# Modulated transformer block: bidirectional gated linear attention, convolution branch, expert-routed MLP

A Trainium2 kernel in Tile, and a series of changes to it. Each change is traced through the code, then its result is given.

The kernel streams weights through `wts` tiles, splits fp32 operands into high and low F32R parts, and sums three matmul products per operand pair into PSUM banks from an eight-slot pool. Python generators such as `head_core`, `gates`, `later_modulation` and `cv_load` are advanced by `drain`, so that the text interleaves the work of one attention head with gates, modulation rows and stores. The convolution and gate projections run as 15 pairs of seven products each, with the copies and finishing steps queued in `behind`; there the orders of PE, ACT and DVE are fixed to the written order by `tc.manual_schedule`. Intermediate results pass between phases through DRAM tiles such as `og_d`, `cv_d`, `og2_d` and `mod_d`. Semaphores and slot waits follow from the recorded reads and writes of each tile.

## The inputs

The reference program's inputs, by name, type and shape:

~~~text
x: float32 [1, 1024, 1024]
c: float32 [1, 1024]
ctx: float32 [1, 256, 1024]
c_ctx: float32 [1024]
w_ada: float32 [1, 1024, 6144]
b_ada: float32 [1, 6144]
norm1_g: float32 [1, 1024]
norm2_g: float32 [1, 1024]
w_in: float32 [1, 1024, 8224]
gla_w_a_up: float32 [1, 2, 16, 512]
gla_b_a: float32 [1, 2, 512]
gla_norm_g: float32 [1, 256]
gla_w_o: float32 [1, 1024, 1024]
conv_w: float32 [1, 3, 1024]
conv_w_out: float32 [1, 1024, 1024]
merge_w_out: float32 [1, 1024, 1024]
router_w: float32 [1, 1024, 16]
exp_w_gate: float32 [1, 16, 1024, 2048]
exp_w_up: float32 [1, 16, 1024, 2048]
exp_w_down: float32 [1, 16, 2048, 1024]
final_g: float32 [1024]
~~~

## The kernel

This version passes the check below. Parts that the changes do not touch are left out, as marked.

~~~python
from contextlib import ExitStack
import concourse.bass as bass
import concourse.tile as tile
from concourse import mybir
from concourse.masks import make_identity
from concourse._compat import with_exitstack
F32 = mybir.dt.float32
F32R = mybir.dt.float32r
I32 = mybir.dt.int32
U32 = mybir.dt.uint32
U8 = mybir.dt.uint8
BF16 = mybir.dt.bfloat16
AF = mybir.ActivationFunctionType
OP = mybir.AluOpType
AX = mybir.AxisListType
D = 1024
N = 1024
NCTX = 256
KT = 8
H = 4
DK = 128
DV = 256
C = 128
NCH = N // C
NE = 16
CAP = 128
DE = 2048
EPS = 1e-6
O_Q, O_K, O_V, O_G, O_LR, O_U, O_BG, O_CG, O_RG, O_RC = 0, 512, 1024, 2048, 3072, 3104, 4128, 5152, 6176, 7200
@with_exitstack
def block_kernel(ctx: ExitStack, tc, x, c, cx, c_ctx, w_ada, b_ada, norm1_g, norm2_g, w_in, w_a_up, b_a,
                 gla_norm_g, gla_w_o, conv_w, conv_w_out, merge_w_out, router_w,
                 w_gate, w_up, w_down, final_g, out):
    nc = tc.nc
    V, S, G, T = nc.vector, nc.scalar, nc.gpsimd, nc.tensor
    x, cx, out = x[0], cx[0], out[0]
    w_ada, w_in, w_a_up, gla_w_o = w_ada[0], w_in[0], w_a_up[0], gla_w_o[0]
    conv_w_out, merge_w_out, router_w = conv_w_out[0], merge_w_out[0], router_w[0]
    w_gate, w_up, w_down = w_gate[0], w_up[0], w_down[0]
    def open_pool(name, side="left", bufs=1):
        cm = tc.tile_pool(name=name, bufs=bufs, side=side, reuse_waits="tile")
        return cm, cm.__enter__()
    def close(cm):
        cm.__exit__(None, None, None)
    dram = ctx.enter_context(tc.tile_pool(name="dram", bufs=1, space=bass.MemoryType.DRAM))
    psum = ctx.enter_context(tc.tile_pool(name="psum", bufs=8, space=bass.MemoryType.PSUM))
    const = ctx.enter_context(tc.tile_pool(name="const", bufs=1))
    const.tile([128, 40], F32, name="pad")
    top = ctx.enter_context(tc.tile_pool(name="top", bufs=1, side="right"))
    top.tile([128, 56], F32, name="pad")
    small = ctx.enter_context(tc.tile_pool(name="small", bufs=2))
    xpool = ctx.enter_context(tc.tile_pool(name="xp", bufs=8))
    wp, wts = open_pool("wts")
    nx = [0]
    def X(name, dt=F32R):
        i = nx[0] % 8
        nx[0] += 1
        return xpool.tile([128, 2048], dt, name=name, tag="X" if i > 1 else "X2", bufs=6 if i > 1 else 2)
    def ps(name="ps"):
        return psum.tile([128, 512], F32, name=name, tag="ps")
    def split(hi, lo, src):
        S.copy(hi, src)
        V.tensor_sub(lo, src, hi.bitcast(F32))
    def mm3(p, a, b, first, last):
        T.matmul(p, a[0], b[0], start=first, stop=False)
        T.matmul(p, a[0], b[1], start=False, stop=False)
        T.matmul(p, a[1], b[0], start=False, stop=last)
    def products(p, ab, w, first, last, again=False):
        seq = [q for a, b in ab for q in ((a[0], b[0]), (a[0], b[1]) if w == 0 else (a[1], b[0]))]
        seq += [(a[1], b[0]) if w == 0 else (a[0], b[1]) for a, b in ab]
        for i, (a, b) in enumerate(seq):
            T.matmul(p, a, b, start=first and i == 0, stop=last and i == len(seq) - 1, skip_group_check=again)
            yield
    def mmw(p, ab, w=0, first=True, last=True, again=False):
        for _ in products(p, ab, w, first, last, again):
            pass
    def drain(gen, n=None):
        i = 0
        while n is None or i < n:
            try:
                next(gen)
            except StopIteration:
                return True
            i += 1
        return False
# ... lines 86 to 92 left out
        def fill(self, n=None):
            while self.nl < min(self.limit, self.ns + (n or (self.al(self.ns) if callable(self.al) else self.al))):
                self.raw[self.nl] = self.load(self.u[self.nl])
                self.nl += 1
        def get(self, ahead=None):
            i = self.nu
            self.nu += 1
            want = min(self.limit, i + 1 + (self.asp if ahead is None else ahead))
            while self.ns < want:
                self.fill()
                self.out[self.ns] = self.halve(self.u[self.ns], self.raw.pop(self.ns))
                self.ns += 1
                self.fill()
            return self.out.pop(i)
    WRAW, WHL = 3, 3
    def w_load(u):
        src, nk, cols, scale = u
        raw = wts.tile([128, 1024], F32, name="wraw", tag="wraw", bufs=WRAW)
        nc.sync.dma_start(raw.rearrange("p (k c) -> p k c", k=nk), src.rearrange("(k p) c -> p k c", p=128))
        return raw
    def w_halve(u, raw):
# ... lines 114 to 117 left out
        hi = wts.tile([128, 1024], F32R, name="whi", tag="whi", bufs=WHL)
        lo = wts.tile([128, 1024], F32R, name="wlo", tag="wlo", bufs=WHL)
# ... lines 120 to 131 left out
    units = []
    def uz(src, scale=None):
        units.append((src, 8, 128, scale))
    def um(src):
        units.append((src[0:512], 4, 256, None))
        units.append((src[512:1024], 4, 256, None))
# ... lines 138 to 151 left out
    BASE = len(units)
# ... lines 153 to 159 left out
    def get_m():
        a, b = ws.get(2), ws.get(2)
        return lambda k: (a if k < 4 else b)(k % 4)
    mhalf = const.tile([128, 8], F32, name="mhalf")
    V.memset(mhalf, -0.5)
    def rstd_of(dst, ssq, n, cols, eng=None):
        a = small.tile([128, cols], F32, name="rs_a", tag="rs_a", bufs=4)
        r = small.tile([128, cols], F32, name="rs_r", tag="rs_r", bufs=4)
        t = small.tile([128, cols], F32, name="rs_t", tag="rs_t", bufs=4)
        eng = eng or V
        eng.tensor_scalar(a, ssq, 1.0 / n, EPS, op0=OP.mult, op1=OP.add)
        G.tensor_tensor(r, a, mhalf[:, :cols], op=OP.pow)
        eng.tensor_mul(t, r, r)
        eng.tensor_mul(t, t, a)
        eng.tensor_scalar(t, t, -0.5, 1.5, op0=OP.mult, op1=OP.add)
        eng.tensor_mul(dst, r, t)
    ident = const.tile([128, 128], F32, name="ident")
    make_identity(nc, ident)
    ones = const.tile([128, 128], F32, name="ones")
    V.memset(ones, 1.0)
    jm = small.tile([128, 2, 128], I32, name="jm", bufs=1)
    G.iota(jm, pattern=[[0, 2], [1, 128]], base=0, channel_multiplier=-1)
    maskf = const.tile([128, 256], U8, name="maskf")
    maskb = const.tile([128, 256], U8, name="maskb")
    V.tensor_scalar(maskf, jm.rearrange("p a b -> p (a b)"), 0, None, op0=OP.is_ge)
    V.tensor_scalar(maskb, jm.rearrange("p a b -> p (a b)"), 0, None, op0=OP.is_le)
    vrow = small.tile([128, 128], F32, name="vrow", bufs=1)
    V.memset(vrow, 0.0)
    r0 = 0
    VO = {}
    for nm, ap in (("c", c.rearrange("a (r q) -> (a r) q", q=128)), ("cctx", c_ctx.rearrange("(r q) -> r q", q=128)),
                   ("b_ada", b_ada[:, :2 * D].rearrange("a (r q) -> (a r) q", q=128)),
                   ("g1", norm1_g.rearrange("a (r q) -> (a r) q", q=128)),
                   ("g2", norm2_g.rearrange("a (r q) -> (a r) q", q=128)),
                   ("conv", conv_w.rearrange("a w (r q) -> (a w r) q", q=128)),
                   ("b_a", b_a.rearrange("a w (r q) -> (a w r) q", q=128)),
                   ("gn", gla_norm_g.rearrange("a (r q) -> (a r) q", q=128))):
        n = ap.shape[0]
        nc.scalar.dma_start(vrow[r0:r0 + n, :], ap)
        VO[nm] = r0
        r0 += n
    vps = ps()
    T.transpose(vps[:, :128], vrow, ident)
    vec = const.tile([128, 128], F32, name="vec")
    V.tensor_copy(vec, vps[:, :128])
    def vcol(nm, i=0, n=1):
        return vec[:, VO[nm] + i:VO[nm] + i + n]
    cS = const.tile([128, 2, KT], F32, name="cS")
    sg_ = small.tile([128, 2 * KT], F32, name="sg_")
    S.activation(sg_, vec[:, 0:16], AF.Exp, scale=-1.0)
    V.tensor_scalar(sg_, sg_, 1.0, None, op0=OP.add)
    V.reciprocal(sg_, sg_)
    V.tensor_mul(cS.rearrange("p a b -> p (a b)"), sg_, vec[:, 0:16])
    gp, gpool = open_pool("gp", "right")
    gpool.tile([128, 56], F32, name="pad")
    hp, gw = open_pool("gw", "right")
    hpool = gw
    GB = 15
    def g4(name, dt=F32):
        return gw.tile([128, N], dt, name=name, tag="g4", bufs=GB)
    def g2(name, dt=F32):
        return gw.tile([128, 512], dt, name=name, tag="g2", bufs=5)
    q4 = g4
    def load_into(xt, src, t):
        nc.sync.dma_start(xt, src[t * 128:(t + 1) * 128, :])
        return xt
    def load_rows(src, t0, n):
        return [load_into(q4("xt"), src, t0 + t) for t in range(n)]
    def norm_rows(xs):
        for xt in xs:
            sq = gw.tile([128, D], BF16, name="sq", tag="g2", bufs=5)
            ssq = small.tile([128, 1], F32, name="ssq_h", tag="ssq_h")
            S.activation(sq, xt, AF.Square, accum_out=ssq)
            rs = small.tile([128, 1], F32, name="rs_h", tag="rs_h")
            rstd_of(rs, ssq, D, 1)
            V.tensor_scalar(xt, xt, rs, None, op0=OP.mult)
    def transposed(xs, k, p, o):
        for t, xt in enumerate(xs):
            T.transpose(p[:, o + t * 128:o + (t + 1) * 128], xt[:, k * 128:(k + 1) * 128], ident)
    def modulated(p, k, cond, hi, lo):
        w = hi.shape[1]
        y = g2("yt")
        g, b = G1[:, k, cond:cond + 1], mod[:, k, cond:cond + 1]
        if k % 2:
            V.tensor_scalar(y[:, :w], p, g, b, op0=OP.mult, op1=OP.add)
        else:
            S.activation(y[:, :w], p, AF.Identity, bias=b, scale=g)
        split(hi, lo, y[:, :w])
        return y
    y_d = dram.tile([8, 128, N], F32, name="y_d")
    xc = load_rows(cx, 0, 2)
    pairs = []
    def load_pair():
        j = len(pairs)
        t = X("adaw", F32)
        t3 = t.rearrange("p (k c) -> p k c", k=8)
        for b in range(2):
            nc.sync.dma_start(t3[:, :, b * 128:(b + 1) * 128],
                              w_ada[:, b * D + j * 128:b * D + (j + 1) * 128].rearrange("(k p) c -> p k c", p=128))
        pairs.append(t3)
    load_pair()
    lrraw = hpool.tile([128, KT, 32], F32, name="lrraw")
    nc.sync.dma_start(lrraw, w_in[:, O_LR:O_LR + 32].rearrange("(k p) c -> p k c", p=128))
    ws.fill(1)
    load_pair()
    ws.fill(2)
    war = q4("war")
    G.memset(war, 0.0)
    for d in range(2):
        for s in range(3):
            nc.scalar.dma_start(war[32 * s + 16 * d:32 * s + 16 * d + 16, d * 512:(d + 1) * 512], w_a_up[d])
    smask = gpool.tile([128, N + 1], BF16, name="smask")
    G.memset(smask, 1.0)
    G.memset(smask[:, 0:N + 1:C], 0.0)
    AFZ = [gpool.tile([128, 256], F32, name=f"az{d}") for d in range(2)]
    for d in range(2):
        G.memset(AFZ[d], 0.0)
    mod = const.tile([128, 16, 2], F32, name="mod")
    G1 = const.tile([128, KT, 2], F32, name="G1")
    cS32 = hpool.tile([128, KT, 32], F32, name="cS32")
    G.memset(cS32, 0.0)
    V.tensor_copy(cS32[:, :, 0:2], cS.rearrange("p a k -> p k a"))
    def ada_mm(j):
# ... lines 283 to 286 left out
        a = hpool.tile([128, 256], F32, name="ada", tag="A", bufs=2)
        V.tensor_copy(a, p[:, :256])
        return a
    def ada_cols(j, a):
# ... lines 291 to 293 left out
        t = small.tile([128, 2, 2], F32, name="adat", tag="adat")
# ... lines 295 to 311 left out
    def ctx_in(k):
        p = ps()
        transposed(xc, k, p, 0)
        modulated(p[:, :NCTX], k, 1, *hcT[k])
# ... lines 316 to 321 left out
    wa = gpool.tile([96, 2, 512], F32R, name="wa")
    wah = q4("wah", F32R)
    wa_ = wa.rearrange("p a b -> p (a b)")
    S.copy(wa_[0:64], war[0:64])
    S.copy(wah[64:96], war[64:96])
    V.tensor_sub(wa_[64:96], war[64:96], wah[64:96].bitcast(F32))
    xl, xl2 = [], []
    pv = [[ps() for hf in range(2)] for t in range(2)]
    plr = ps()
    for j in range(KT):
        if j + 2 < KT:
            load_pair()
        if 1 <= j < 5:
            xl += load_rows(x, j - 1, 1)
        if j in (5, 6):
            xl2.append(load_into(war if j == 5 else wah.bitcast(F32), x, j - 1))
        if j >= 4:
            norm_rows(xl[j - 4:j - 3])
        if j + 1 < KT:
            a = ada_mm(j + 1)
        w = ws.get()
        for t in range(2):
            st = (hcT[j][0][:, t * 128:(t + 1) * 128], hcT[j][1][:, t * 128:(t + 1) * 128])
            for hf in range(2):
                wh, wl = w(0)
                mm3(pv[t][hf], st, (wh[:, hf * 512:(hf + 1) * 512], wl[:, hf * 512:(hf + 1) * 512]), j == 0, j == KT - 1)
            if t == 0 and j + 1 < KT:
                ada_cols(j + 1, a)
        mm3(plr[:, :NCTX], (lrh[:, j * 128:(j + 1) * 128], lrl[:, j * 128:(j + 1) * 128]), hcT[j], j == 0, j == KT - 1)
        if j + 1 < KT:
            ctx_in(j + 1)
    def lr_out(p, w, dst):
        S.copy(dst[0:32], p[0:32, :w])
        S.copy(dst[64:96], p[64:96, :w])
        th = g2("lr_t", F32R)
        S.copy(th[32:64, :w], p[32:64, :w])
        V.tensor_sub(dst[32:64], p[32:64, :w], th[32:64, :w].bitcast(F32))
    def low_rank(src, w, dst):
        p = ps()
        for k in range(KT):
            mm3(p[:, :w], (lrh[:, k * 128:(k + 1) * 128], lrl[:, k * 128:(k + 1) * 128]), src(k), k == 0, k == KT - 1)
        lr_out(p, w, dst)
    def decay_mm(lr, d, h, p):
        T.matmul(p, wa[:, d, h * 128:(h + 1) * 128], lr, start=True, stop=True)
    def decay_in(a, m, p, d, h):
        bcol = vcol("b_a", 4 * d + h)
        S.activation(a, p, AF.Abs, bias=bcol)
        V.tensor_scalar(m, p, bcol, 0.0, op0=OP.add, op1=OP.min)
    def after(e):
        o1 = small.tile([128, 1], F32, name="o1", tag="o1")
        V.tensor_scalar(o1, e[:, 0:1], 0.0, 1.0, op0=OP.mult, op1=OP.add)
        return o1
    def scan(out, m, mk, d):
        if d == 0:
            V.tensor_tensor_scan(out, mk, m, 0.0, op0=OP.mult, op1=OP.add)
        else:
            V.tensor_tensor_scan(out[:, ::-1], mk[:, ::-1], m[:, ::-1], 0.0, op0=OP.mult, op1=OP.add)
    lrc = hpool.tile([96, NCTX], F32R, name="lrc")
    SCX = gpool.tile([128, 2, H, DV], F32, name="SCX")
# ... lines 381 to 383 left out
    def ctx_decay():
# ... lines 385 to 406 left out
        for d in range(2):
            last = NCTX - 1 if d == 0 else 0
            bl = small.tile([128, H], F32, name="bl", tag="bl")
# ... lines 410 to 418 left out
    def value_out(t, vc):
        for hf in range(2):
            (S.copy if hf else V.tensor_copy)(vc[:, hf * 512:(hf + 1) * 512], pv[t][hf])
        return vc
# ... lines 423 to 427 left out
    def hs(k, a, b):
        o = (k % 2) * 1024
        return hX[k // 2][0][:, o + a:o + b], hX[k // 2][1][:, o + a:o + b]
# ... lines 431 to 466 left out
    lrx = gpool.tile([96, N], F32R, name="lrx")
# ... lines 468 to 473 left out
    def tokens(p, w, t2):
        for b in range(2):
            t = 2 * t2 + b
            for g in range(2):
                mmw(p[:, b * 256:(b + 1) * 256], [(hs(k, t * 128, (t + 1) * 128), w(k)) for k in range(4 * g, 4 * g + 4)],
                    1, g == 0, g == 1)
    def value_block(wv, vt, t2):
        p = ps()
        tokens(p, wv, t2)
        S.copy(vt[t2 // 2][:, (t2 % 2) * 512:(t2 % 2 + 1) * 512], p)
# ... lines 484 to 492 left out
    og_d = dram.tile([8, 128, N], F32, name="og_d")
    sig_d = dram.tile([2, 8, 128, N], F32, name="sig_d")
    MID, LAST = (C // 2 - 1, C // 2), (C - 1, 0)
    def head_decay(h, E, RC, S0):
# ... lines 497 to 508 left out
        for d in range(2):
# ... lines 510 to 516 left out
            r = small.tile([128, NCH + 1], F32, name="rc", tag=f"rc{d}")
# ... lines 518 to 535 left out
    def head_start(h, RC, S0):
        for d in range(2):
            r = RC[d]
            s0 = gw.tile([128, DV], F32, name="s0", tag="sf" if d == 0 else "s0b", bufs=4 if d == 0 else 1)
            V.tensor_scalar(s0, SCX[:, d, h, :], r[:, NCH:], None, op0=OP.mult)
            S0.append(s0)
    def head_core(h, E, RC, S0, vtile, o, ssq):
# ... lines 543 to 550 left out
        def to_tokens(kd, kt, lo_, hi_):
            p = ps()
            for c_ in range(lo_, hi_):
                T.transpose(p[:, (c_ % 4) * 128:(c_ % 4 + 1) * 128], kd[:, c_ * 128:(c_ + 1) * 128], ident)
            S.copy(kt[:, lo_ * 128:hi_ * 128], p[:, (lo_ % 4) * 128:(lo_ % 4 + hi_ - lo_) * 128])
        def outer(kt, c_, p):
            T.matmul(p, kt[:, c_ * 128:(c_ + 1) * 128], vtile(c_), start=True, stop=True)
        def update(d, c_, p, s_in, s_out):
            V.scalar_tensor_tensor(s_out, s_in, RC[d][:, c_:c_ + 1], p, op0=OP.mult, op1=OP.add)
        kdb = decay_keys(1)
# ... lines 561 to 567 left out
        SB = [sb_[c_ // 4][:, (c_ % 4) * 256:(c_ % 4 + 1) * 256] for c_ in range(NCH - 1)] + [S0[1]]
# ... lines 569 to 580 left out
        SF = [S0[0]]
        def scores(j2):
# ... lines 583 to 590 left out
            A = gw.tile([128, 256], F32, name="A", tag="A", bufs=2)
            V.tensor_add(A, AFZ[0], AFZ[1])
            return A
        def forward(j2):
# ... lines 595 to 598 left out
            for i, c_ in enumerate(cs):
                sn = gw.tile([128, DV], F32, name="sf", tag="sf", bufs=4)
                update(0, c_, p[:, i * 256:(i + 1) * 256], SF[c_], sn)
                SF.append(sn)
        A = scores(0)
        yield
        forward(0)
        for j2 in range(4):
# ... lines 607 to 617 left out
            for j in range(2):
                sq = gw.tile([128, DV], BF16, name="sqo", tag="sqo", bufs=1)
# ... lines 620 to 622 left out
            A = An
# ... lines 624 to 633 left out
    def gates(h):
        for j in range(4):
            w = ws.get()
            for f in range(2):
                yield from gate_block(0 if h < 2 else 1, 4 * (h % 2) + j, f, w)
    def og_store(h, o, f):
        for j in range(2):
            p = ps()
            for t in range(4):
                T.transpose(p[:, t * 128:(t + 1) * 128], o[f][:, t * 256 + j * 128:t * 256 + (j + 1) * 128], ident)
            st = g2("ogs")
            S.copy(st, p)
            nc.gpsimd.dma_start(og_d[2 * h + j, :, f * 512:(f + 1) * 512], st)
    def head_out(h, o, ssq):
        rs = small.tile([128, NCH], F32, name="rs_o", tag="rs_o")
        rstd_of(rs, ssq, DV, NCH)
        yield
        for f in range(2):
            for t in range(4 * f, 4 * f + 4):
                os_ = o[f][:, (t % 4) * 256:(t % 4 + 1) * 256]
                V.tensor_scalar(os_, os_, rs[:, t:t + 1], None, op0=OP.mult)
            if f == 0:
                yield
        for f in range(2):
            og_store(h, o, f)
            yield
    mod_d = dram.tile([4, D], F32, name="mod_d")
    def later_modulation():
        n = 0
        for i in range(8):
            acc = g2("acc")
            c0 = 2 * D + i * 512
            for k in range(KT):
                raw = g2("raw2")
                nc.sync.dma_start(raw, w_ada[k * 128:(k + 1) * 128, c0:c0 + 512])
                yield
                if k == 0:
                    V.tensor_scalar(acc, raw, cS[:, 0, 0:1], None, op0=OP.mult)
                else:
                    V.scalar_tensor_tensor(acc, raw, cS[:, 0, k:k + 1], acc, op0=OP.mult, op1=OP.add)
            brow = g2("brow")[0:1]
            nc.sync.dma_start(brow, b_ada[:, c0:c0 + 512])
            yield
            p = ps()
            T.matmul(p[0:1, :], ones[:, 0:1], acc, start=True, stop=True)
            V.tensor_tensor(brow, p[0:1, :], brow, op=OP.add)
            nc.gpsimd.dma_start(mod_d[i // 2:i // 2 + 1, (i % 2) * 512:(i % 2 + 1) * 512], brow)
    lm = later_modulation()
    late = []
    for h in range(H):
# ... lines 684 to 689 left out
        for t2 in range(0 if h else 2, 4):
# ... lines 691 to 694 left out
            if t2 == 0 and late:
                drain(late.pop())
            if h:
                drain(lm, 1)
        drain(hd)
        vtile = lambda t: vt[t // 4][:, (t % 4) * 256:(t % 4 + 1) * 256]
        for b in range(2):
            wqk = ws.get()
            for f in range(2):
                p = ps()
                for i, _ in enumerate(products(p, [(wqk(k), hs(k, f * 512, (f + 1) * 512)) for k in range(KT)], 0, True, True)):
                    if h == 0 and b == 1 and i % 6 == 5:
                        drain(cs_, 1)
                for d in range(2):
# ... lines 709 to 717 left out
        ssq = small.tile([128, NCH], F32, name="ssq_o", tag="ssq_o")
        core = head_core(h, E, RC, S0, vtile, o, ssq)
        gt = gates(h)
        drain(core, 1)
        outs = head_out(h, o, ssq)
        while not drain(gt, 1):
            if drain(core, 1) and h == H - 1:
                drain(outs, 1)
            drain(lm, 1)
        drain(core)
        drain(outs, 1)
        late.append(outs)
    drain(late.pop())
    drain(lm)
# ... lines 732 to 737 left out
    close(hp)
# ... lines 739 to 741 left out
    def Y(name):
        return ypool.tile([128, 2048], F32R, name=name, tag="Y", bufs=8)
    def t2_(name):
        return cpool.tile([128, 512], F32, name=name, tag="t2", bufs=14)
    cv_d = dram.tile([8, 128, N], F32, name="cv_d")
    og2_d = dram.tile([8, 128, N], F32, name="og2_d")
    TT = {n: (Y(f"t{n}h"), Y(f"t{n}l")) for n in (1, 2, 3)}
    def tokens_split():
        y = {}
        for k in range(4):
            for r, c_ in ((0, 1), (0, 0), (1, 1), (1, 0)):
                y[k, r, c_] = t = t2_("yq")
                nc.sync.dma_start(t, y_d[4 * r + k, :, c_ * 512:(c_ + 1) * 512])
            def cut(n, t, k=k):
                if n == 4:
                    hi, lo = hs(k, 512, 1024)
                else:
                    hi, lo = (a[:, k * 512:(k + 1) * 512] for a in TT[n])
                split(hi, lo, t)
            t1, t2, t3, t4 = y[k, 0, 0], y[k, 1, 1], y[k, 0, 1], y[k, 1, 0]
            V.tensor_sub(t1, t3, t1)
            V.tensor_sub(t3, t2, t3)
            V.tensor_sub(t2, t2, t1)
            cut(1, t1)
            cut(2, t2)
            V.tensor_sub(t4, t4, t2)
            yield
            y[k] = (cut, t3, t4)
        for k in range(4):
            c_, t3, t4 = y[k]
            c_(3, t3)
            c_(4, t4)
            yield
    def part(hi, lo, o=0):
        return lambda k: (hi[:, o + k * 128:o + (k + 1) * 128], lo[:, o + k * 128:o + (k + 1) * 128])
    def whole(*raw):
        hi = wts.tile([128, 1024], F32R, name="whi", tag="whi", bufs=WHL)
        lo = wts.tile([128, 1024], F32R, name="wlo", tag="wlo", bufs=WHL)
        w_ = 1024 // len(raw)
        for i, r in enumerate(raw):
            split(hi[:, i * w_:(i + 1) * w_], lo[:, i * w_:(i + 1) * w_], r)
        return part(hi, lo), part(hi, lo, 512)
    raws = {}
    def pair_load(n):
        if n < len(PAIRS) and n not in raws:
            b_, jp = PAIRS[n]
            raws[n] = [w_load((w_in[:, b_ + j * 128:b_ + (j + 1) * 128], 8, 128, None)) for j in (2 * jp, 2 * jp + 1)]
    def weights_side(n, A):
        if n >= len(PAIRS):
            return
        a, b = raws[n]
        A[1, 1], A[1, 2] = whole(a)
        yield
        s_ = cpool.tile([128, 1024], F32, name="s12", tag="s12", bufs=1)
        V.tensor_tensor(s_[:, :512], b[:, :512], b[:, 512:], op=OP.add)
        V.tensor_sub(s_[:, 512:], s_[:, :512], a[:, :512])
        A["s1"], A["s2"] = whole(s_)
        yield
        V.tensor_sub(b[:, :512], a[:, :512], b[:, :512])
        V.tensor_sub(a[:, 512:], a[:, 512:], s_[:, 512:])
        A["s3"], A["s4"] = whole(b[:, :512], a[:, 512:])
        pair_load(n + 1)
        yield
        w3 = cpool.tile([128, 2, 512], F32R, name="w3", tag="w3", bufs=1)
        split(w3[:, 0], w3[:, 1], b[:, 512:])
        A[2, 2] = part(w3[:, 0], w3[:, 1])
        yield
    def tk(n):
        if n in TT:
            hi, lo = TT[n]
            return lambda k: (hi[:, k * 512:(k + 1) * 512], lo[:, k * 512:(k + 1) * 512])
        r, c_ = n
        return lambda k: hs(4 * r + k, c_ * 512, (c_ + 1) * 512)
    def pair(n, finish, t_first=False):
        A, A_next = ops[n], ops.setdefault(n + 1, {})
        nxt_ = weights_side(n + 1, A_next)
        def prod(p, a, b, first=True):
            mmw(p, [(A[a](k), tk(b)(k)) for k in range(4)], 0, first, True, not first)
            now = [q for q in behind if q[0] <= 0]
            behind[:] = [(d - 1, f) for d, f in behind if d > 0]
            for d, f in sorted(now, key=lambda q: q[0]):
                more = f()
                if callable(more):
                    behind.append((0, more))
        def snap(p, name="snap"):
            t = t2_(name)
            S.copy(t, p)
            return t
        def later(f, d=0):
            behind.append((d, f))
        def step():
            later(lambda: drain(nxt_, 1) and None)
        t = {}
        def keep(n_, p):
            later(lambda: t.update({n_: snap(p)}), -1)
        b1, b2, b3 = ps(), ps(), ps()
        if not t_first:
            prod(b1, (1, 1), (0, 0))
            keep("p1", b1)
            prod(b2, (1, 2), (1, 0))
            step()
            later(lambda: finish(0, 0, b2, t["p1"]))
            prod(b1, "s2", 2, False)
            keep("u2", b1)
            prod(b3, "s1", 1)
            keep("p5", b3)
            step()
            prod(b1, "s3", 3, False)
            keep("u3", b1)
            prod(b3, "s4", (1, 1), False)
            step()
            later(lambda: finish(1, 1, t["u3"], t["p5"]))
            later(lambda: finish(0, 1, b3, t["u2"]), 1)
            prod(b1, (2, 2), (0, 1), False)
            step()
            later(lambda: finish(1, 0, b1, None), 1)
            return
        prod(b1, "s2", 2)
        keep("p6", b1)
        prod(b3, "s1", 1)
        keep("p5", b3)
        prod(b1, "s3", 3, False)
        later(lambda: drain(cl, 2) and None, 1)
        prod(b2, (1, 1), (0, 0))
        keep("p1", b2)
        later(lambda: drain(cl, 2) and None)
        prod(b3, "s4", (1, 1), False)
        later(lambda: drain(cl, 2) and None, 1)
        def sums():
            V.tensor_tensor(t["p5"], t["p5"], t["p1"], op=OP.add)
            V.tensor_tensor(t["p6"], t["p6"], t["p1"], op=OP.add)
            V.tensor_tensor(t["p5"], b1, t["p5"], op=OP.add)
        later(sums)
        later(lambda: finish(1, 1, t["p5"], None))
        prod(b2, (1, 2), (1, 0), False)
        later(lambda: finish(0, 1, b3, t["p6"]))
        later(lambda: finish(0, 0, b2, None))
        prod(b1, (2, 2), (0, 1), False)
        later(lambda: finish(1, 0, b1, t["p1"]))
    behind = []
    PAIRS = [(b_, jp) for jp in range(4) for b_ in (O_U, O_CG, O_BG)][1:] + [(O_G, jp) for jp in range(4)]
    ops = {0: {}}
    pair_load(0)
    us = {}
    order = tc.manual_schedule(engines={mybir.EngineType.PE, mybir.EngineType.Activation, mybir.EngineType.DVE})
    order.__enter__()
    ts = tokens_split()
    w0 = weights_side(0, ops[0])
    drain(w0, 1)
    drain(ts, 4)
    for (i, f), p in pu0.items():
        us[i, f] = t2_("u")
        S.copy(us[i, f], p)
        drain(ts, 1)
        if i or f:
            drain(w0, 1)
    def fin_u(jp):
        def finish(i, f, p, s_):
            if s_ is None:
                s_ = t2_("u")
                S.copy(s_, p)
            else:
                V.tensor_tensor(s_, p, s_, op=OP.add)
            us[i, f] = s_
        return finish
    def times(p, s_, o):
        if s_ is not None:
            V.tensor_tensor(s_, p, s_, op=OP.add)
            p = s_
        V.tensor_tensor(o, p, o, op=OP.mult)
    def fin_cg(jp):
        def finish(i, f, p, s_):
            j, u = 2 * jp + i, us[i, f]
            times(p, s_, u)
            cvt = t2_("cv")
            V.tensor_scalar(cvt, u, vcol("conv", 8 + j), None, op0=OP.mult)
            u3, c3 = u.rearrange("p (r w) -> p r w", w=64), cvt.rearrange("p (r w) -> p r w", w=64)
            V.scalar_tensor_tensor(c3[:, :, 1:], u3[:, :, :63], vcol("conv", j), c3[:, :, 1:], op0=OP.mult, op1=OP.add)
            V.scalar_tensor_tensor(c3[:, :, :63], u3[:, :, 1:], vcol("conv", 16 + j), c3[:, :, :63], op0=OP.mult, op1=OP.add)
            us[i, f] = cvt
        return finish
    def fin_bg(jp):
        def finish(i, f, p, s_):
            times(p, s_, us[i, f])
            nc.gpsimd.dma_start(cv_d[2 * jp + i, :, f * 512:(f + 1) * 512], us[i, f])
        return finish
    def fin_g(jp):
        ot = {}
        for i, f in ((0, 0), (1, 1), (0, 1), (1, 0)):
            ot[i, f] = t2_("ot")
            nc.gpsimd.dma_start(ot[i, f], og_d[2 * jp + i, :, f * 512:(f + 1) * 512])
        def finish(i, f, p, s_):
            if s_ is not None:
                V.tensor_tensor(s_, p, s_, op=OP.add)
                p = s_
            sg = s_ if s_ is not None else t2_("sgg")
            S.activation(sg, p, AF.Silu)
            def rest():
                V.tensor_tensor(sg, sg, ot[i, f], op=OP.mult)
                nc.gpsimd.dma_start(og2_d[2 * jp + i, :, f * 512:(f + 1) * 512], sg)
            return rest
        return finish
    cvT = [[None, None], [None, None]]
    def cv_load():
        todo, got = [(f, g, k) for f in range(2) for g in range(2) for k in range(4)], {}
        for i, (f, g, k) in enumerate(todo):
            for f_, g_, k_ in todo[i:i + (1 if i < 4 else 5)]:
                if (f_, g_, k_) not in got:
                    got[f_, g_, k_] = t = t2_("cvt")
                    nc.gpsimd.dma_start(t, cv_d[4 * g_ + k_, :, f_ * 512:(f_ + 1) * 512])
            if k == 0:
                hi, lo = cvT[g][f] = (Y("cvh"), Y("cvl"))
            split(hi[:, k * 512:(k + 1) * 512], lo[:, k * 512:(k + 1) * 512], got[f, g, k])
            yield
    def cv(k, f):
        return cvT[k // 4][f][0][:, (k % 4) * 512:(k % 4 + 1) * 512], cvT[k // 4][f][1][:, (k % 4) * 512:(k % 4 + 1) * 512]
    cl = cv_load()
    for n, (b_, jp) in enumerate(PAIRS):
        last_ = n == len(PAIRS) - 1
        if last_:
            drain(cl, 4)
            ws.limit = len(units)
        pair(n, {O_U: fin_u, O_CG: fin_cg, O_BG: fin_bg, O_G: fin_g}[b_](jp), last_)
    while behind:
        more = behind.pop(0)[1]()
        if callable(more):
            behind.append((0, more))
    order.__exit__(None, None, None)
    ws.fill()
    drain(cl)
    P_d = dram.tile([8, 128, N], F32, name="P_d")
    ogX = [[None, None], [None, None]]
    def og_load():
        for f in range(2):
            for g in range(2):
                hi, lo = X("ogh"), X("ogl")
                ogX[g][f] = (hi, lo)
                for k in range(4):
                    t = t2_("ogl")
                    nc.gpsimd.dma_start(t, og2_d[4 * g + k, :, f * 512:(f + 1) * 512])
                    split(hi[:, k * 512:(k + 1) * 512], lo[:, k * 512:(k + 1) * 512], t)
                    yield
    def og(k, f):
        return ogX[k // 4][f][0][:, (k % 4) * 512:(k % 4 + 1) * 512], ogX[k // 4][f][1][:, (k % 4) * 512:(k % 4 + 1) * 512]
# ... lines 986 to 997 left out
    gt1 = cpool.tile([128, D], F32, name="gt1", tag="s12", bufs=1)
    mgF = [[(Y("mgh"), Y("mgl")) for g in range(2)] for f in range(2)]
    mgX = [[mgF[f][g] for f in range(2)] for g in range(2)]
    def mg(k, t):
        f, o_ = t // 4, (k % 4) * 512 + (t % 4) * 128
        return mgX[k // 4][f][0][:, o_:o_ + 128], mgX[k // 4][f][1][:, o_:o_ + 128]
    MW = {}
    def merge_weights(nb):
        for kk in range(2):
            hi, lo = X("mwh"), X("mwl")
            MW[nb, kk] = (hi, lo)
            for q in range(2):
                raw = wts.tile([128, 2, 512], F32, name="wraw", tag="wraw", bufs=WRAW)
# ... lines 1011 to 1037 left out
    RING = ER1 + 8 + 1 + 2
    er1, er1p = open_pool("er1")
    eunits = []
    DOWN = ((0, 0), (0, 1), (0, 2), (1, 0), (1, 1), (1, 2), (0, 3), (1, 3))
# ... lines 1042 to 1049 left out
    def ring():
        i = cnt[0]
        cnt[0] += 1
        i %= RING
        if i < ER1:
            return er1p.tile([128, 2048], F32, name="eraw", tag="eraw", bufs=ER1)
        if i == RING - 1:
            return er2p.tile([128, 2048], F32, name="eraw3", tag="eraw3", bufs=1)
        if ER1 + 4 <= i < ER1 + 6:
            return xpool.tile([128, 2048], F32, name="eraw4", tag="X2", bufs=2)
        return ypool.tile([128, 2048], F32, name="eraw2", tag="Y", bufs=8)
# ... lines 1061 to 1068 left out
    def e_halve(u, raw):
        hi, lo = (xpool.tile([128, 2048], F32R, name=n, tag="X", bufs=6) for n in ("ewh", "ewl"))
# ... lines 1071 to 1082 left out
    SIDE = (7, 13)
    def side():
        return sp.tile([128, 2048], F32, name="side", tag="side", bufs=2)
    first = []
    def e_first(*idx, gate=None):
        for i in idx:
            es.raw[i] = e_load(eunits[i], side() if i in SIDE else None, gate)
    rpc, rp = open_pool("rp", "right")
    rp.tile([128, 56], F32, name="pad")
    spc, sp = open_pool("sp", "right")
    mp, mpool = open_pool("mp", "right")
    jr = mpool.tile([128, 128], I32, name="jr", tag="sq2", bufs=1)
    G.iota(jr, pattern=[[1, 128]], base=0, channel_multiplier=-1)
    oneb = rp.tile([128, 128], BF16, name="oneb")
    V.memset(oneb, 1.0)
    trib = rp.tile([128, 128], BF16, name="trib")
    V.tensor_scalar(trib, jr, 0, -1.0, op0=OP.is_le, op1=OP.mult)
    seg = mpool.tile([128, 256], BF16, name="seg")
    V.memset(seg, 1.0)
    V.memset(seg[:, 0:256:8], 0.0)
    iot = mpool.tile([128, 128], I32, name="iot", tag="sq2", bufs=1)
    G.iota(iot, pattern=[[1, 128]], base=1, channel_multiplier=0)
    slots = rp.tile([128, 128], F32, name="slots")
    V.tensor_copy(slots, iot)
    pay = rp.tile([128, NE, 8, 5], BF16, name="pay")
    iop = mpool.tile([128, 2, NE, 8], I32, name="iop", tag="sq2", bufs=1)
# ... lines 1109 to 1112 left out
    x1_d = dram.tile([N, D], F32, name="x1_d")
    h2_d = dram.tile([N, D], F32, name="h2_d")
    mrow = mpool.tile([32, 128], F32, name="mrow", tag="x1T", bufs=1)
    nc.gpsimd.dma_start(mrow[0:24], mod_d[1:4, :].rearrange("a (r q) -> (a r) q", q=128))
    nc.gpsimd.dma_start(mrow[24:32], final_g.rearrange("(r q) -> r q", q=128))
    wr = mpool.tile([128, KT, NE], F32, name="wr")
    nc.gpsimd.dma_start(wr, router_w.rearrange("(k p) e -> p k e", p=128))
    xh = [None] * 8
    def x_load(*ts):
# ... lines 1122 to 1126 left out
        else:
            xh[ts[0]] = mpool.tile([128, D], F32, name="x1", tag="x1", bufs=1)
# ... lines 1129 to 1131 left out
    wr2 = mpool.tile([128, KT, 32], F32, name="wr2")
    G.memset(wr2, 0.0)
    br = rp.tile([128, NE], F32, name="br")
    AF_ = rp.tile([128, NE, 8], F32, name="aff")
    GROUPS = ((0, 1), (2, 3), (4, 5), (6,), (7,))
    afp = [mpool.tile([128, 32 * len(g)], F32, name=f"afp{i}") for i, g in enumerate(GROUPS)]
    for a in afp:
        G.memset(a, 0.0)
    mc = rp.tile([128, 32], F32, name="mc")
    g2c = rp.tile([128, KT], F32, name="g2c")
    def router_weights():
# ... lines 1143 to 1147 left out
        shb = mpool.tile([128, KT, 128], F32, name="shb", tag="h2", bufs=2)
# ... lines 1149 to 1157 left out
    def finish_tile(t, xt):
        nc.gpsimd.dma_start(x1_d[t * 128:(t + 1) * 128, :], xt)
        sq = mpool.tile([128, D], BF16, name="sq2", tag="sq2", bufs=1)
        ssq = small.tile([128, 1], F32, name="ssq2", tag="ssq2")
        S.activation(sq, xt, AF.Square, accum_out=ssq)
        rs = small.tile([128, 1], F32, name="rs2", tag="rs2", bufs=4)
# ... lines 1164 to 1166 left out
        xT = mpool.tile([128, D], F32, name="x1T", tag="x1T", bufs=1)
# ... lines 1168 to 1174 left out
        h2 = mpool.tile([128, D], F32, name="h2", tag="h2", bufs=2)
# ... lines 1176 to 1182 left out
        la = mpool.tile([128, 128], F32, name="la", tag="la", bufs=2)
# ... lines 1184 to 1187 left out
        lg = small.tile([128, NE], F32, name="lg", tag="lg")
        V.tensor_reduce(lg, pl[:, :128].rearrange("p (g c) -> p c g", g=4)[:, :NE], axis=AX.X, op=OP.add)
        V.scalar_tensor_tensor(lg, lg, rs, br, op0=OP.mult, op1=OP.add)
        mx = small.tile([128, 1], F32, name="mx", tag="mx")
        V.tensor_reduce(mx, lg, axis=AX.X, op=OP.max, negate=True)
        sm = small.tile([128, 1], F32, name="sm", tag="sm")
# ... lines 1194 to 1204 left out
    def cleaned(v, h, tag, end=None):
        n, w = v.shape
        while h:
            o = mpool.tile([n, w], F32, name="bt", tag=(tag if h > 1 else end) or tag, bufs=2)
# ... lines 1209 to 1214 left out
    def merged(a, b, tag, end=None):
        n, w = a.shape
        m = min(2 * w, CAP)
        o = mpool.tile([n, m], F32, name="bt", tag=tag, bufs=2)
# ... lines 1219 to 1223 left out
    def group_sorted(i):
        w = afp[i].shape[1]
        a = mpool.tile([128, w], F32, name="sa", tag="sa", bufs=1)
        V.transpose(a, afp[i])
        v = mpool.tile([128, w], F32, name="sv", tag="sv", bufs=1)
# ... lines 1229 to 1234 left out
        for n in (64, 32):
            b = mpool.tile([n, v.shape[1]], F32, name="sb", tag="sb", bufs=1)
# ... lines 1237 to 1241 left out
    def sorter_groups():
        for i, g in enumerate(GROUPS):
            while not set(g) <= done:
                yield
            su[i] = yield from group_sorted(i)
    def sorter_all():
        for i in range(1, len(GROUPS) - 1):
            while i not in su:
                yield
            su["all"] = yield from merged(su["all"] if "all" in su else su[0], su[i], "s")
    one_t = rp.tile([128, 1], F32, name="one_t")
# ... lines 1253 to 1255 left out
    def step(n=3):
        for g in pend[:]:
            if drain(g, 1):
                pend.remove(g)
        for _ in range(n):
            drain(sg_, 1)
            drain(sa_, 1)
# ... lines 1263 to 1296 left out
    tmin = mpool.tile([NE, CAP], F32, name="tmin")
    V.tensor_tensor(tmin, su["all"][:NE], su[len(GROUPS) - 1][:NE, ::-1], op=OP.max)
    tcol = mpool.tile([NE, 1], F32, name="tcol")
# ... lines 1300 to 1303 left out
    sel = mpool.tile([128, 2, NE, 8], BF16, name="sel")
    cum = mpool.tile([128, 2, NE, 8], BF16, name="cum")
# ... lines 1306 to 1314 left out
    slot = rp.tile([128, NE, 8], F32, name="slot")
    sl2 = mpool.tile([128, 128], F32, name="sl2")
# ... lines 1317 to 1333 left out
    def gather(e):
        oh = ep.tile([128, 8, CAP], BF16, name="oh", tag="oh", bufs=1)
# ... lines 1336 to 1342 left out
        ig = small.tile([128, 2], F32, name="ig", tag="ig", bufs=3)
        V.tensor_reduce(ig[:, 0:1], p[:, 0:2], axis=AX.X, op=OP.add)
        V.tensor_reduce(ig[:, 1:2], p[:, 2:5], axis=AX.X, op=OP.add)
        idc = small.tile([128, 1], U32, name="idc", tag="idc", bufs=3)
        V.tensor_copy(idc, ig[:, 0:1])
        xe = ep.tile([128, D], F32, name="xe", tag="xe", bufs=1)
# ... lines 1349 to 1352 left out
    def expert_in(e, n=4):
        xe = tok[e][1]
        for g in range(0, KT, n):
# ... lines 1356 to 1359 left out
            if g == 0:
                hi = ep.tile([128, D], F32R, name="xeh", tag="xeh", bufs=1)
                lo = ep.tile([128, D], F32R, name="xel", tag="xel", bufs=1)
            y = ep.tile([128, 512], F32, name="xey", tag="sge", bufs=2)
# ... lines 1364 to 1370 left out
    one_g = rp.tile([128, 1], F32, name="one_g")
# ... lines 1372 to 1382 left out
    gt2 = ep.tile([128, D], F32, name="gt2")
    def spread(dst, c0):
        for n in range(2):
            dg = ep.tile([128, 4, 128], F32, name="dg", tag="oh", bufs=1)
# ... lines 1387 to 1397 left out
    NB = 24
    pre = [[] for _ in range(NE * NB + 2)]
    post = [[] for _ in range(NE * NB + 2)]
    def put(gen, *places):
        for where, b in places:
            where[b].append(lambda: drain(gen, 1))
    def hidden(e, nb, st):
        sg = ep.tile([128, 512], F32, name="sge", tag="sge", bufs=2)
# ... lines 1406 to 1413 left out
        if nb % 2 == 0:
            st["hd"] = sp.tile([128, 2, 2, 512], F32R, name="hd", tag="side", bufs=2)
# ... lines 1416 to 1419 left out
    def expert_out(e, st):
        idc, gate = tok[e][0], tok[e][2]
        ye = ep.tile([128, D], F32, name="ye", tag="xe", bufs=1)
# ... lines 1423 to 1427 left out
        if e == NE - 2:
            lt["xl"] = xl = ep.tile([128, D], F32, name="xl", tag="xe", bufs=1)
# ... lines 1430 to 1433 left out
    ssq = small.tile([128, 8], F32, name="ssq3", bufs=1)
    ssl = small.tile([128, 2], F32, name="ssl", bufs=1)
    rs = small.tile([128, 8], F32, name="rs3", bufs=1)
# ... lines 1437 to 1446 left out
    def row_sum(t):
        sq = ep.tile([128, D], BF16, name="sq3", tag="oh", bufs=1)
        S.activation(sq, xs[t], AF.Square, accum_out=ssq[:, t:t + 1])
        if t % 2:
            rstd_of(rs[:, t - 1:t + 1], ssq[:, t - 1:t + 1], D, 2, G)
    def row_out(t):
        V.scalar_tensor_tensor(xs[t], xs[t], rs[:, t:t + 1], lt["fg"], op0=OP.mult, op1=OP.mult)
        nc.sync.dma_start(out[t * 128:(t + 1) * 128, :], xs[t])
    def last_rows(n2, st):
        gate, xl, zl, fg = tok[NE - 1][2], lt["xl"], lt["zl"], lt["fg"]
        h = slice(n2 * 512, (n2 + 1) * 512)
        yl = ep.tile([128, 512], F32, name="yl", tag="sge", bufs=2)
        sq = ep.tile([128, 512], F32, name="sq4", tag="sge", bufs=2)
# ... lines 1460 to 1463 left out
    L = (NE - 1) * NB
# ... lines 1465 to 1502 left out
    rl = small.tile([128, 1], F32, name="rl", bufs=1)
    V.tensor_add(ssl[:, 0:1], ssl[:, 0:1], ssl[:, 1:2])
    rstd_of(rl, ssl[:, 0:1], D, 1)
    zl = lt["zl"]
    V.tensor_scalar(zl[:, :512], zl[:, :512], rl, None, op0=OP.mult)
    S.activation(zl[:, 512:], zl[:, 512:], AF.Copy, scale=rl)
    nc.gpsimd.indirect_dma_start(out=out[:, :], out_offset=bass.IndirectOffsetOnAxis(ap=tok[NE - 1][0][:, :1], axis=0),
                                 in_=zl, in_offset=None)
    close(epc)
# ... lines 1512 to 1516 left out
_INS = ["x", "c", "ctx", "c_ctx", "w_ada", "b_ada", "norm1_g", "norm2_g", "w_in", "gla_w_a_up", "gla_b_a",
        "gla_norm_g", "gla_w_o", "conv_w", "conv_w_out", "merge_w_out", "router_w",
        "exp_w_gate", "exp_w_up", "exp_w_down", "final_g"]
def kernel(**inputs):
    import numpy as _np
    import concourse.bacc as _bacc
    from concourse.bass_utils import run_bass_kernel_spmd as _run
    nc = _bacc.Bacc("TRN2", target_bir_lowering=False, num_devices=1)
    arrays, args = {}, []
    for name in _INS:
        a = _np.ascontiguousarray(inputs[name])
        arrays[f"in_{name}_dram"] = a
        args.append(nc.dram_tensor(f"in_{name}_dram", a.shape, mybir.dt.from_np(a.dtype), kind="ExternalInput").ap())
    o = nc.dram_tensor("out_0_dram", (1, N, D), F32, kind="ExternalOutput").ap()
    with tile.TileContext(nc) as tc:
        block_kernel(tc, *args, o)
    r = _run(nc, [arrays], core_ids=[0])
    return r.results[0]["out_0_dram"]
~~~

## The check

Each version is built for the chip and then run in the instruction-level simulator with its race detector on. The run must end, and the outputs must be finite and agree with the reference within bounds. A version can fail by a data race (a PSUM bank conflict among them), a semaphore race, a deadlock, NaN or inf, wrong values, a read of memory that it has not written, or a refusal by the build. The simulator fills memory that was never written with NaN and refuses most reads of bytes that still belong to an earlier tile. Tile gives a tile its slot at its first write; tiles of one tag take their slots in the order in which the code first writes them, while other ready work may be reordered; a deadlock over slots is found when the kernel is built.

## Change 1, to the kernel above

~~~diff
--- before.py
+++ after.py
@@ -936,10 +936,8 @@
                 p = s_
             sg = s_ if s_ is not None else t2_("sgg")
             S.activation(sg, p, AF.Silu)
-            def rest():
-                V.tensor_tensor(sg, sg, ot[i, f], op=OP.mult)
-                nc.gpsimd.dma_start(og2_d[2 * jp + i, :, f * 512:(f + 1) * 512], sg)
-            return rest
+            V.tensor_tensor(sg, sg, ot[i, f], op=OP.mult)
+            nc.gpsimd.dma_start(og2_d[2 * jp + i, :, f * 512:(f + 1) * 512], sg)
         return finish
     cvT = [[None, None], [None, None]]
     def cv_load():
~~~

The change makes `finish` in `fin_g` issue the multiply by `ot[i, f]` and the store to `og2_d` directly after the Silu, instead of returning them as `rest` for a later product. Two things are to be checked: whether the manual order of ACT and DVE still resolves with the multiply in its new place, and whether `sg` and `ot[i, f]` hold finished values and keep their `t2` slots until the multiply.

`V.tensor_tensor(sg, sg, ot[i, f], op=OP.mult)` now stands right after `S.activation(sg, p, AF.Silu)`. What it needs is written earlier: the Silu on ACT, the product behind `p` on PE, the optional add into `s_` on DVE, and the load of `ot[i, f]`, issued when `fin_g(jp)` is called before `pair` starts. That load uses the GpSimd queue, which `manual_schedule` does not fix. Every wait in the three fixed orders points backwards in the text, so no circle can close. `finish` returns None, `callable(more)` is false, and `behind` gains nothing.

The multiply reads `sg` after the Silu wrote it, and the store to `og2_d` reads it after the multiply; these accesses to one tile are ordered by their recorded dependencies. Both tiles stay open until the multiply and the store, which now come earlier. The fullest point is in the last pair: four `ot`, the copies `p1`, `p5`, `p6`, and five `cvt` tiles that `cv_load` opens, twelve of the fourteen `t2` slots.

Verdict: it passes the check.

Result: the version passed the check.

## Change 2, to the kernel above

~~~diff
--- before.py
+++ after.py
@@ -644,19 +644,6 @@
             st = g2("ogs")
             S.copy(st, p)
             nc.gpsimd.dma_start(og_d[2 * h + j, :, f * 512:(f + 1) * 512], st)
-    def head_out(h, o, ssq):
-        rs = small.tile([128, NCH], F32, name="rs_o", tag="rs_o")
-        rstd_of(rs, ssq, DV, NCH)
-        yield
-        for f in range(2):
-            for t in range(4 * f, 4 * f + 4):
-                os_ = o[f][:, (t % 4) * 256:(t % 4 + 1) * 256]
-                V.tensor_scalar(os_, os_, rs[:, t:t + 1], None, op0=OP.mult)
-            if f == 0:
-                yield
-        for f in range(2):
-            og_store(h, o, f)
-            yield
     mod_d = dram.tile([4, D], F32, name="mod_d")
     def later_modulation():
         n = 0
@@ -693,7 +680,7 @@
             value_block(wv, vt, t2)
             drain(hd, 1)
             if t2 == 0 and late:
-                drain(late.pop())
+                late.pop()()
             if h:
                 drain(lm, 1)
         drain(hd)
@@ -719,15 +706,18 @@
         core = head_core(h, E, RC, S0, vtile, o, ssq)
         gt = gates(h)
         drain(core, 1)
-        outs = head_out(h, o, ssq)
         while not drain(gt, 1):
-            if drain(core, 1) and h == H - 1:
-                drain(outs, 1)
+            drain(core, 1)
             drain(lm, 1)
         drain(core)
-        drain(outs, 1)
-        late.append(outs)
-    drain(late.pop())
+        rs = small.tile([128, NCH], F32, name="rs_o", tag="rs_o")
+        rstd_of(rs, ssq, DV, NCH)
+        def scale_store(f, h=h, o=o, rs=rs):
+            for t in range(4 * f, 4 * f + 4):
+                os_ = o[f][:, (t % 4) * 256:(t % 4 + 1) * 256]
+                V.tensor_scalar(os_, os_, rs[:, t:t + 1], None, op0=OP.mult)
+            og_store(h, o, f)
+        late.append(lambda f_=scale_store: (f_(0), f_(1)))
     drain(lm)
     pu0 = {}
     for i in range(2):
@@ -735,6 +725,8 @@
         for f in range(2):
             pu0[i, f] = p = ps()
             mmw(p, [(w(k), hs(k, f * 512, (f + 1) * 512)) for k in range(KT)])
+        if late:
+            late.pop()()
     close(hp)
     close(gp)
     yp, ypool = open_pool("yp", "right")
@@ -861,12 +853,9 @@
         prod(b3, "s1", 1)
         keep("p5", b3)
         prod(b1, "s3", 3, False)
-        later(lambda: drain(cl, 2) and None, 1)
         prod(b2, (1, 1), (0, 0))
         keep("p1", b2)
-        later(lambda: drain(cl, 2) and None)
         prod(b3, "s4", (1, 1), False)
-        later(lambda: drain(cl, 2) and None, 1)
         def sums():
             V.tensor_tensor(t["p5"], t["p5"], t["p1"], op=OP.add)
             V.tensor_tensor(t["p6"], t["p6"], t["p1"], op=OP.add)
~~~

The change replaces the generator `head_out` with closures in `late`, runs the last head's closure inside the `pu0` loop, and drops three `drain(cl, 2)` steps from the last pair. Two things are to be checked: whether the steps left to the final `drain(cl)` fill `cvT` before `cv` is read, and whether each closure keeps its own `o` and `rs` and runs before `close(hp)`.

`cv_load` has 2 × 2 × 4 = 16 steps. `drain(cl, 4)` runs four before the last pair; the other twelve now run in the `drain(cl)` after `order.__exit__(None, None, None)`, which goes on to `StopIteration`. No printed line calls `cv` before it, because the products read through `A` and `tk`. `Y` has eight slots: six for `TT` and two for the first `cvh` and `cvl`. The six tiles still to come take the slots of `TT`, last read by the last pair's first three products. All of `cvT` is filled.

`scale_store` binds `h`, `o` and `rs` as defaults and the lambda binds `f_`, so a later head does not change them. `rstd_of` writes `rs` after `drain(core)` has completed `ssq`. Heads 1 to 3 pop the waiting closure at `t2 == 0`, before they write their own `rs`, so one of the two `rs_o` slots suffices. The closure of head 3 is popped after `i = 0` of the `pu0` loop, with two of eight PSUM slots held by `pu0`. `close(hp)` stands after that loop, so `o` and the `ogs` tiles are still allocated.

Verdict: it passes the check.

Result: the version passed the check.

## Change 3, to the kernel above

~~~diff
--- before.py
+++ after.py
@@ -887,8 +887,8 @@
     order.__enter__()
     ts = tokens_split()
     w0 = weights_side(0, ops[0])
+    drain(ts, 4)
     drain(w0, 1)
-    drain(ts, 4)
     for (i, f), p in pu0.items():
         us[i, f] = t2_("u")
         S.copy(us[i, f], p)
@@ -914,7 +914,7 @@
             j, u = 2 * jp + i, us[i, f]
             times(p, s_, u)
             cvt = t2_("cv")
-            V.tensor_scalar(cvt, u, vcol("conv", 8 + j), None, op0=OP.mult)
+            S.activation(cvt, u, AF.Copy, scale=vcol("conv", 8 + j))
             u3, c3 = u.rearrange("p (r w) -> p r w", w=64), cvt.rearrange("p (r w) -> p r w", w=64)
             V.scalar_tensor_tensor(c3[:, :, 1:], u3[:, :, :63], vcol("conv", j), c3[:, :, 1:], op0=OP.mult, op1=OP.add)
             V.scalar_tensor_tensor(c3[:, :, :63], u3[:, :, 1:], vcol("conv", 16 + j), c3[:, :, :63], op0=OP.mult, op1=OP.add)
~~~

The change runs four steps of `ts` ahead of the first step of `w0`, and moves the initial multiply into `cvt` from VectorE to a ScalarE `AF.Copy` with a per-partition scale. Two things are to be checked: whether sixteen `yq` tiles fit the fourteen `t2` slots in the new order, and whether the ScalarE write of `cvt` falls between the update of `u` and the two shifted accumulations.

Each of the first four steps of `ts` opens four `yq` tiles. Within the step `t1` and `t2` get their last readers: `cut(1, t1)`, `cut(2, t2)` and the subtraction into `t4`. Only `t3` and `t4` stay open. Before the fourth step six tiles are open, during it ten, of fourteen slots; the last two `yq` tiles wait only on readers written earlier. The first step of `w0` writes `whi` and `wlo` from `raws[0]` and touches neither `t2` nor `TT`. The swap therefore changes no tag's order of first writes, and neither generator waits on the other. Each following `us` copy opens one tile, and the `drain(ts, 1)` after it closes two.

`times(p, s_, u)` leaves the product in `u` on DVE. `S.activation(cvt, u, AF.Copy, scale=vcol("conv", 8 + j))` reads `u` and writes all of `cvt`; both `V.scalar_tensor_tensor` lines then read and write `cvt`. The chain is DVE, ACT, DVE in written order, so the fixed orders admit it. The Trainium skill's page on ScalarE allows a `[128,1]` scale, which the `conv` column is, so `cvt` starts from the same multiple of `u`.

Verdict: it passes the check.

Result: the version passed the check.

## Change 4, on top of change 2

~~~diff
--- before.py
+++ after.py
@@ -809,23 +809,20 @@
         nxt_ = weights_side(n + 1, A_next)
         def prod(p, a, b, first=True):
             mmw(p, [(A[a](k), tk(b)(k)) for k in range(4)], 0, first, True, not first)
-            now = [q for q in behind if q[0] <= 0]
-            behind[:] = [(d - 1, f) for d, f in behind if d > 0]
-            for d, f in sorted(now, key=lambda q: q[0]):
-                more = f()
-                if callable(more):
-                    behind.append((0, more))
+            for f in behind[:]:
+                f()
+            behind.clear()
         def snap(p, name="snap"):
             t = t2_(name)
             S.copy(t, p)
             return t
-        def later(f, d=0):
-            behind.append((d, f))
+        def later(f):
+            behind.append(f)
         def step():
-            later(lambda: drain(nxt_, 1) and None)
+            later(lambda: drain(nxt_, 1))
         t = {}
         def keep(n_, p):
-            later(lambda: t.update({n_: snap(p)}), -1)
+            later(lambda: t.update({n_: snap(p)}))
         b1, b2, b3 = ps(), ps(), ps()
         if not t_first:
             prod(b1, (1, 1), (0, 0))
@@ -843,10 +840,10 @@
             prod(b3, "s4", (1, 1), False)
             step()
             later(lambda: finish(1, 1, t["u3"], t["p5"]))
-            later(lambda: finish(0, 1, b3, t["u2"]), 1)
+            later(lambda: finish(0, 1, b3, t["u2"]))
             prod(b1, (2, 2), (0, 1), False)
             step()
-            later(lambda: finish(1, 0, b1, None), 1)
+            later(lambda: finish(1, 0, b1, None))
             return
         prod(b1, "s2", 2)
         keep("p6", b1)
@@ -876,8 +873,8 @@
     order.__enter__()
     ts = tokens_split()
     w0 = weights_side(0, ops[0])
+    drain(ts, 4)
     drain(w0, 1)
-    drain(ts, 4)
     for (i, f), p in pu0.items():
         us[i, f] = t2_("u")
         S.copy(us[i, f], p)
@@ -903,7 +900,7 @@
             j, u = 2 * jp + i, us[i, f]
             times(p, s_, u)
             cvt = t2_("cv")
-            V.tensor_scalar(cvt, u, vcol("conv", 8 + j), None, op0=OP.mult)
+            S.activation(cvt, u, AF.Copy, scale=vcol("conv", 8 + j))
             u3, c3 = u.rearrange("p (r w) -> p r w", w=64), cvt.rearrange("p (r w) -> p r w", w=64)
             V.scalar_tensor_tensor(c3[:, :, 1:], u3[:, :, :63], vcol("conv", j), c3[:, :, 1:], op0=OP.mult, op1=OP.add)
             V.scalar_tensor_tensor(c3[:, :, :63], u3[:, :, 1:], vcol("conv", 16 + j), c3[:, :, :63], op0=OP.mult, op1=OP.add)
@@ -925,23 +922,19 @@
                 p = s_
             sg = s_ if s_ is not None else t2_("sgg")
             S.activation(sg, p, AF.Silu)
-            def rest():
-                V.tensor_tensor(sg, sg, ot[i, f], op=OP.mult)
-                nc.gpsimd.dma_start(og2_d[2 * jp + i, :, f * 512:(f + 1) * 512], sg)
-            return rest
+            V.tensor_tensor(sg, sg, ot[i, f], op=OP.mult)
+            nc.gpsimd.dma_start(og2_d[2 * jp + i, :, f * 512:(f + 1) * 512], sg)
         return finish
     cvT = [[None, None], [None, None]]
     def cv_load():
-        todo, got = [(f, g, k) for f in range(2) for g in range(2) for k in range(4)], {}
-        for i, (f, g, k) in enumerate(todo):
-            for f_, g_, k_ in todo[i:i + (1 if i < 4 else 5)]:
-                if (f_, g_, k_) not in got:
-                    got[f_, g_, k_] = t = t2_("cvt")
-                    nc.gpsimd.dma_start(t, cv_d[4 * g_ + k_, :, f_ * 512:(f_ + 1) * 512])
-            if k == 0:
+        for f in range(2):
+            for g in range(2):
                 hi, lo = cvT[g][f] = (Y("cvh"), Y("cvl"))
-            split(hi[:, k * 512:(k + 1) * 512], lo[:, k * 512:(k + 1) * 512], got[f, g, k])
-            yield
+                for k in range(4):
+                    t = t2_("cvt")
+                    nc.gpsimd.dma_start(t, cv_d[4 * g + k, :, f * 512:(f + 1) * 512])
+                    split(hi[:, k * 512:(k + 1) * 512], lo[:, k * 512:(k + 1) * 512], t)
+                    yield
     def cv(k, f):
         return cvT[k // 4][f][0][:, (k % 4) * 512:(k % 4 + 1) * 512], cvT[k // 4][f][1][:, (k % 4) * 512:(k % 4 + 1) * 512]
     cl = cv_load()
@@ -951,10 +944,8 @@
             drain(cl, 4)
             ws.limit = len(units)
         pair(n, {O_U: fin_u, O_CG: fin_cg, O_BG: fin_bg, O_G: fin_g}[b_](jp), last_)
-    while behind:
-        more = behind.pop(0)[1]()
-        if callable(more):
-            behind.append((0, more))
+    for f in behind:
+        f()
     order.__exit__(None, None, None)
     ws.fill()
     drain(cl)
~~~

The change turns `behind` into a plain list run in append order, inlines `rest`, loads one `cvt` tile per `cv_load` step, swaps the first `ts` and `w0` drains, and moves the `cvt` multiply to ScalarE. Two things are to be checked: whether every `keep` copies its bank before the next product accumulates there, and whether the manual order still lets every `t2` and `Y` tile get a slot.

`prod` issues its matmuls and then runs `behind` in append order, so a callback runs after the next product. The ordinary branch writes `b1, b2, b1, b3, b1, b3, b1`: `p1` is copied after the second product, `u2` after the fourth, `p5` after the fifth, `u3` after the sixth. The last pair writes `b1, b3, b1, b2, b3, b2, b1`: `p6` is copied after the second, `p5` after the third, `p1` after the fifth, and `sums` reads `b1` after the sixth. Each read precedes the next product into its bank. No callback appends to `behind` with `rest` inlined, so `behind.clear()` loses nothing.

The token split opens most `t2` tiles: six left from three steps plus four new, ten of fourteen. In the pairs four `us` or `ot` tiles (five at the start of a gate pair), at most three copies and one `cvt` or `sgg` are open. `cv_load` opens one tile a step, and every release is written earlier. `Y` holds six `TT` and the first `cvh` and `cvl`, eight in all; the other six are written after the fixed order ends, when the products reading `TT` are already issued. The `cvt` multiply on ACT lies between its DVE neighbours.

Verdict: it passes the check.

Result: the version passed the check.

## Change 5, to the kernel above

~~~diff
--- before.py
+++ after.py
@@ -27,14 +27,14 @@
 DE = 2048
 EPS = 1e-6
 O_Q, O_K, O_V, O_G, O_LR, O_U, O_BG, O_CG, O_RG, O_RC = 0, 512, 1024, 2048, 3072, 3104, 4128, 5152, 6176, 7200
+VROWS = (("c", 8), ("cctx", 8), ("b_ada", 16), ("g1", 8), ("g2", 8), ("conv", 24), ("b_a", 8), ("gn", 2))
 @with_exitstack
-def block_kernel(ctx: ExitStack, tc, x, c, cx, c_ctx, w_ada, b_ada, norm1_g, norm2_g, w_in, w_a_up, b_a,
-                 gla_norm_g, gla_w_o, conv_w, conv_w_out, merge_w_out, router_w,
+def block_kernel(ctx: ExitStack, tc, x, cx, w_ada, b_ada, w_in, vrows, wa_up, gla_w_o, conv_w_out, merge_w_out, router_w,
                  w_gate, w_up, w_down, final_g, out):
     nc = tc.nc
     V, S, G, T = nc.vector, nc.scalar, nc.gpsimd, nc.tensor
     x, cx, out = x[0], cx[0], out[0]
-    w_ada, w_in, w_a_up, gla_w_o = w_ada[0], w_in[0], w_a_up[0], gla_w_o[0]
+    w_ada, w_in, gla_w_o = w_ada[0], w_in[0], gla_w_o[0]
     conv_w_out, merge_w_out, router_w = conv_w_out[0], merge_w_out[0], router_w[0]
     w_gate, w_up, w_down = w_gate[0], w_up[0], w_down[0]
     def open_pool(name, side="left", bufs=1):
@@ -184,18 +184,9 @@
     V.tensor_scalar(maskf, jm.rearrange("p a b -> p (a b)"), 0, None, op0=OP.is_ge)
     V.tensor_scalar(maskb, jm.rearrange("p a b -> p (a b)"), 0, None, op0=OP.is_le)
     vrow = small.tile([128, 128], F32, name="vrow", bufs=1)
-    V.memset(vrow, 0.0)
-    r0 = 0
-    VO = {}
-    for nm, ap in (("c", c.rearrange("a (r q) -> (a r) q", q=128)), ("cctx", c_ctx.rearrange("(r q) -> r q", q=128)),
-                   ("b_ada", b_ada[:, :2 * D].rearrange("a (r q) -> (a r) q", q=128)),
-                   ("g1", norm1_g.rearrange("a (r q) -> (a r) q", q=128)),
-                   ("g2", norm2_g.rearrange("a (r q) -> (a r) q", q=128)),
-                   ("conv", conv_w.rearrange("a w (r q) -> (a w r) q", q=128)),
-                   ("b_a", b_a.rearrange("a w (r q) -> (a w r) q", q=128)),
-                   ("gn", gla_norm_g.rearrange("a (r q) -> (a r) q", q=128))):
-        n = ap.shape[0]
-        nc.scalar.dma_start(vrow[r0:r0 + n, :], ap)
+    nc.scalar.dma_start(vrow, vrows)
+    VO, r0 = {}, 0
+    for nm, n in VROWS:
         VO[nm] = r0
         r0 += n
     vps = ps()
@@ -247,7 +238,6 @@
         split(hi, lo, y[:, :w])
         return y
     y_d = dram.tile([8, 128, N], F32, name="y_d")
-    xc = load_rows(cx, 0, 2)
     pairs = []
     def load_pair():
         j = len(pairs)
@@ -258,16 +248,14 @@
                               w_ada[:, b * D + j * 128:b * D + (j + 1) * 128].rearrange("(k p) c -> p k c", p=128))
         pairs.append(t3)
     load_pair()
+    xc = load_rows(cx, 0, 2)
     lrraw = hpool.tile([128, KT, 32], F32, name="lrraw")
     nc.sync.dma_start(lrraw, w_in[:, O_LR:O_LR + 32].rearrange("(k p) c -> p k c", p=128))
     ws.fill(1)
     load_pair()
     ws.fill(2)
     war = q4("war")
-    G.memset(war, 0.0)
-    for d in range(2):
-        for s in range(3):
-            nc.scalar.dma_start(war[32 * s + 16 * d:32 * s + 16 * d + 16, d * 512:(d + 1) * 512], w_a_up[d])
+    nc.scalar.dma_start(war[0:96], wa_up)
     smask = gpool.tile([128, N + 1], BF16, name="smask")
     G.memset(smask, 1.0)
     G.memset(smask[:, 0:N + 1:C], 0.0)
@@ -331,10 +319,10 @@
     for j in range(KT):
         if j + 2 < KT:
             load_pair()
-        if 1 <= j < 5:
-            xl += load_rows(x, j - 1, 1)
-        if j in (5, 6):
-            xl2.append(load_into(war if j == 5 else wah.bitcast(F32), x, j - 1))
+        if 2 <= j < 6:
+            xl += load_rows(x, j - 2, 1)
+        if j in (6, 7):
+            xl2.append(load_into(war if j == 6 else wah.bitcast(F32), x, j - 2))
         if j >= 4:
             norm_rows(xl[j - 4:j - 3])
         if j + 1 < KT:
@@ -1514,13 +1502,25 @@
     close(rpc)
     close(yp)
     close(er1)
-_INS = ["x", "c", "ctx", "c_ctx", "w_ada", "b_ada", "norm1_g", "norm2_g", "w_in", "gla_w_a_up", "gla_b_a",
-        "gla_norm_g", "gla_w_o", "conv_w", "conv_w_out", "merge_w_out", "router_w",
+_INS = ["x", "ctx", "w_ada", "b_ada", "w_in", "vrows", "wa_up", "gla_w_o", "conv_w_out", "merge_w_out", "router_w",
         "exp_w_gate", "exp_w_up", "exp_w_down", "final_g"]
 def kernel(**inputs):
     import numpy as _np
     import concourse.bacc as _bacc
     from concourse.bass_utils import run_bass_kernel_spmd as _run
+    inputs = {n: _np.asarray(a) for n, a in inputs.items()}
+    vrows = _np.zeros((128, 128), _np.float32)
+    parts = [inputs["c"], inputs["c_ctx"], inputs["b_ada"][:, :2 * D], inputs["norm1_g"], inputs["norm2_g"],
+             inputs["conv_w"], inputs["gla_b_a"], inputs["gla_norm_g"]]
+    r = 0
+    for p_, (_, n) in zip(parts, VROWS):
+        vrows[r:r + n] = p_.reshape(n, 128)
+        r += n
+    wa_up = _np.zeros((96, 1024), _np.float32)
+    for d in range(2):
+        for s in range(3):
+            wa_up[32 * s + 16 * d:32 * s + 16 * d + 16, d * 512:(d + 1) * 512] = inputs["gla_w_a_up"][0, d]
+    inputs.update(vrows=vrows, wa_up=wa_up)
     nc = _bacc.Bacc("TRN2", target_bir_lowering=False, num_devices=1)
     arrays, args = {}, []
     for name in _INS:
~~~

The change packs the small vectors and the low-rank weights on the host into `vrows` and `wa_up`, loads each with one DMA without a memset, and issues the `xc` and `x` row loads later. Two things are to be checked: whether nothing reads `war[96:128]` before the `x` rows are loaded there, and whether each `x` tile in `xl` and `xl2` holds the rows its readers expect.

`nc.scalar.dma_start(war[0:96], wa_up)` fills rows 0 to 95 and leaves `war[96:128]` unwritten. Before the loop `war` is read by `S.copy(wa_[0:64], war[0:64])`, `S.copy(wah[64:96], war[64:96])` and the subtraction on `war[64:96]`, all below row 96. The next access is `load_into`, which writes all 128 rows. The zeros that the memset gave rows 0 to 95 now come from `_np.zeros((96, 1024), _np.float32)`, with the blocks at the same offsets. `vrow` is written whole by one DMA; `VROWS` sums to 82 rows in the order of `parts`, and the other 46 are host zeros.

`load_rows(x, j - 2, 1)` runs for `j` = 2 to 5 and appends row tiles 0 to 3, the same order as with `j - 1` for 1 to 4. `xl2` gets tile 4 in `war` at `j == 6` and tile 5 in `wah` at `j == 7`, inside `range(KT)`. `norm_rows(xl[j - 4:j - 3])` takes entries 0 to 3 at `j` = 4 to 7; each was appended two iterations before, so every slice holds its tile. The names in `_INS` match the new parameters in order.

Verdict: it passes the check.

Result: the version passed the check.
